# A change to a kernel

A Trainium2 kernel in raw Bass. Each change is traced through the code before it is run; then its result is given, and at the end why.

## The inputs

From the reference program:

~~~python
D_MODEL = 1024
BATCH = 1
SEQ = 1024
DEPTH = 1
RET_HEADS = 4
RET_QK_DIM = D_MODEL // RET_HEADS
RET_V_DIM = 2 * RET_QK_DIM
RET_QK_WIDTH = RET_HEADS * RET_QK_DIM
RET_V_WIDTH = RET_HEADS * RET_V_DIM
RET_CHUNK = 128
ROPE_BASE = 10000.0
LRU_WIDTH = D_MODEL
LRU_BLOCK = 256
LRU_BLOCKS = LRU_WIDTH // LRU_BLOCK
LRU_CONV = 4
LRU_C = 8.0
FFN_HIDDEN = ((8 * D_MODEL // 3 + 255) // 256) * 256
FFN_CONV = 3
NORM_EPS = 1e-6
GN_EPS = 1e-5
IN_SIZES = (RET_QK_WIDTH, RET_QK_WIDTH, RET_V_WIDTH, RET_V_WIDTH, LRU_WIDTH, LRU_WIDTH, D_MODEL, D_MODEL)
IN_WIDTH = sum(IN_SIZES)
SPLIT_POINTS = [int(v) for v in np.cumsum(IN_SIZES)[:-1]]
kernel_name = "hybrid_retention_rglru_convffn"
_drawn_inputs = setup_inputs
def setup_inputs(seed: int = 0) -> dict:
    key = jax.random.key(seed)
    ks = jax.random.split(key, 24)
    f = jnp.float32
    def nrm(k, shape, scale):
        return jax.random.normal(k, shape, f) * scale
    u = jax.random.uniform(ks[12], (DEPTH, LRU_WIDTH), f, 0.9, 0.999)
    a0 = u ** (1.0 / LRU_C)
    return {
        "x": nrm(ks[0], (BATCH, SEQ, D_MODEL), 1.0),
        "in_norm_g": 1.0 + nrm(ks[1], (DEPTH, D_MODEL), 0.02),
        "w_in": nrm(ks[2], (DEPTH, D_MODEL, IN_WIDTH), D_MODEL ** -0.5),
        "ret_gn_g": 1.0 + nrm(ks[3], (DEPTH, RET_V_WIDTH), 0.02),
        "w_ret_o": nrm(ks[4], (DEPTH, RET_V_WIDTH, D_MODEL), RET_V_WIDTH ** -0.5),
        "lru_conv_w": nrm(ks[5], (DEPTH, LRU_CONV, LRU_WIDTH), LRU_CONV ** -0.5),
        "lru_conv_b": nrm(ks[6], (DEPTH, LRU_WIDTH), 0.02),
        "lru_w_a": nrm(ks[7], (DEPTH, LRU_BLOCKS, LRU_BLOCK, LRU_BLOCK), LRU_BLOCK ** -0.5),
        "lru_b_a": nrm(ks[8], (DEPTH, LRU_BLOCKS, LRU_BLOCK), 0.02),
        "lru_w_i": nrm(ks[9], (DEPTH, LRU_BLOCKS, LRU_BLOCK, LRU_BLOCK), LRU_BLOCK ** -0.5),
        "lru_b_i": nrm(ks[10], (DEPTH, LRU_BLOCKS, LRU_BLOCK), 0.02),
        "lru_a_param": jnp.log(a0) - jnp.log1p(-a0),
        "w_rnn_o": nrm(ks[13], (DEPTH, LRU_WIDTH, D_MODEL), LRU_WIDTH ** -0.5),
        "w_out": nrm(ks[14], (DEPTH, D_MODEL, D_MODEL), D_MODEL ** -0.5),
        "ffn_norm_g": 1.0 + nrm(ks[15], (DEPTH, D_MODEL), 0.02),
        "w_up": nrm(ks[16], (DEPTH, D_MODEL, 2 * FFN_HIDDEN), D_MODEL ** -0.5),
        "ffn_conv_w": nrm(ks[17], (DEPTH, FFN_CONV, 2 * FFN_HIDDEN), FFN_CONV ** -0.5),
        "ffn_conv_b": nrm(ks[18], (DEPTH, 2 * FFN_HIDDEN), 0.02),
        "w_down": nrm(ks[19], (DEPTH, FFN_HIDDEN, D_MODEL), FFN_HIDDEN ** -0.5),
        "final_norm_g": 1.0 + nrm(ks[20], (D_MODEL,), 0.02),
    }
def setup_inputs(seed=0):
    import zlib
    import numpy as np
    out = dict(_drawn_inputs(seed))
    spreads = {}
    factors = {'in_norm_g': 3.117,
     'ret_gn_g': 8.0,
     'lru_b_a': 54.286,
     'lru_b_i': 40.632,
     'ffn_norm_g': 11.371,
     'ffn_conv_b': 11.302,
     'final_norm_g': 8.7,
     'lru_conv_b': 3.65}
    for name, (base, spread) in spreads.items():
        noise = np.random.default_rng([zlib.crc32(name.encode()), seed]).standard_normal(out[name].shape)
        drawn = base * np.exp(spread * noise) if base else spread * noise
        out[name] = __import__('jax').numpy.asarray(drawn.astype(out[name].dtype))
    for name, factor in factors.items():
        out[name] = (out[name] * factor).astype(out[name].dtype)
    return out
~~~

## The kernel

This version passes the check below. Parts that the changes do not touch are left out, as marked.

~~~python
import concourse.bass as bass
from concourse import mybir
F32 = mybir.dt.float32
F32R = mybir.dt.float32r
ALU = mybir.AluOpType
ACT = mybir.ActivationFunctionType
P = 128
D = 1024
S = 1024
KT = D // P
HALF = 512
HEADS = 4
CHUNK = 128
# ... lines 14 to 16 left out
BC = 256
BE = KT * BC
# ... lines 19 to 22 left out
KD = FFN // P // 2
# ... lines 24 to 37 left out
HI, LO = 0, 1
# ... lines 39 to 41 left out
LAST_PAIR = 19
# ... lines 43 to 45 left out
R_KT = HEADS * VD // P // 2
# ... lines 47 to 80 left out
def build(nc, a):
    ds = bass.ds
    top = [nc.sbuf_base + (-nc.sbuf_base) % 64]
    def at(name, shape, dt, offset):
        n = 4
        for x in shape[1:]:
            n *= x
        assert offset + n <= nc.sbuf_top, (name, offset + n - nc.sbuf_top)
        return nc.alloc_sbuf_tensor_at(name, shape, dt, offset=offset), offset + n
# ... lines 90 to 102 left out
    raw = fixed("raw", [P, 2, BE])
    WS = top[0]
    ws = fixed("ws", [P, 2, 2, BE], F32R)
    A = top[0] + (-top[0]) % 1024
    B = A + 64 * 1024
    C = B + 64 * 1024
    K1 = 1024
    x_in, e = at("x_in", [P, 4, D], F32, B)
    xn_in, _ = at("xn_in", [P, 4, D], F32, e)
    x_late, _ = at("x_late", [P, 4, D], F32, B + 48 * K1)
    xt1, _ = at("xt1", [P, KT, HALF], F32, B)
    c12f, _ = at("c12f", [P, 4, HALF], F32, C + 16 * K1 + 512)
    ones, e = at("ones", [P, P], F32, C)
    rsb, _ = at("rsb", [P, 4, P], F32, e)
    actv, _ = at("actv", [P, 2, 2, 2, 4, HALF], F32R, A)
    def ax(p, k, half, cols=slice(0, HALF)):
# ... lines 119 to 122 left out
    gws, _ = at("gws", [P, 2, 4 * BC], F32R, e)
    stg, _ = at("stg", [P, 2, S], F32, e)
    stage, _ = at("stage", [P, 2, 4 + S], F32, A21)
# ... lines 126 to 128 left out
    yr, _ = at("yr", [P, 2, 2, KT, HALF], F32R, B)
    xc, e = at("xc", [P, 2, 2, S], F32, B)
    gel, e = at("gel", [P, 2, 2, S], F32, e)
    xcs, _ = at("xcs", [P, 2, 2, S], F32R, e)
# ... lines 133 to 135 left out
    yacc, _ = at("yacc", [P, KT, S], F32, A)
    qkv, e = at("qkv", [P, 2, 1024], F32, A + 32 * K1)
# ... lines 138 to 140 left out
    def chunk_set(tag, e):
# ... lines 142 to 144 left out
        stt_, e = at("state" + tag, [P, 2, HALF], F32, e + K1)
# ... lines 146 to 148 left out
    state, state_s, ktm, sc, scs, on = chunk_set("", A)
    tr, _ = at("tr", [P, 4, 4, BC], F32, A21)
    wsr = [at(f"wsr{u}", [P, 2, 2, HALF], F32R, WS + 16 * u * K1)[0] for u in range(2)]
# ... lines 152 to 159 stand in the diff
    R0 = A + 112 * K1
    sc1, e = at("sc1", [P, 2, 4, HALF], F32R, B)
    sc3, e = at("sc3", [P, 2, 4, HALF], F32R, e)
    sc4, e = at("sc4", [P, 2, 4, HALF], F32R, e)
    sc2, e = at("sc2", [P, 2, 4, HALF], F32R, e)
    c3f, e = at("c3f", [P, 4, HALF], F32, B)
    c2f, e = at("c2f", [P, 4, HALF], F32, e)
    caf, e = at("caf", [P, 4, HALF], F32, B + 32 * K1)
    cbf, e = at("cbf", [P, 4, HALF], F32, e)
    xs, _ = at("xs", [P, 7, 2, 4, HALF], F32R, A)
    A11, A12, A22, S2, S1, S3, S4 = 0, 6, 4, 2, 5, 1, 3
    s3f, e = at("s3f", [P, 4, HALF], F32, A + 48 * K1)
    s1f, _ = at("s1f", [P, 4, HALF], F32, e)
    a22f, e = at("a22f", [P, 4, HALF], F32, R0)
    fst, _ = at("fst", [P, 2, 2, 4 + S], F32, e)
    t4x, _ = at("t4x", [P, 2, 4, P], F32R, e)
    a11f, e = at("a11f", [P, 4, HALF], F32, e + 8 * K1)
    a12f, e = at("a12f", [P, 4, HALF], F32, e + 512)
    gt, _ = at("gt", [P, 2, S], F32, R0)
    vt, _ = at("vt", [P, 2, S], F32, R0 + 24 * K1 + 512)
# ... lines 180 to 186 left out
    tq, _ = at("tq", [P, 4, BC], F32, A21 + 12 * K1)
# ... lines 188 to 192 left out
    sqr, _ = at("sqr", [P, 2, D], F32, WS + 22 * K1)
# ... lines 194 to 205 left out
    names = """alone const_in cs_in xt0 xt1 xt2 xt3 xt4 xt5 xt6 xt7 raw0 raw1 whi0 whi1 wsp0 wsp1 blk0 blk1 ini
        wa_in wa_hi wa_lo xt1_in xt1_f rb rb_ps
        ss_done std_done rs_done xn_done tr_ps nhi_done nsp_done
        a21_st a21_in job v_evac evac rope_st rot_done stage_free ost0 ost1 sto0 sto1 conv_st
        qr0 qr1 gr0 gr1 qhi qsp sc_ps sc_mk sc_hi sc_sp kt_ps km_hi km_done o_done u_ps t_done s_hi s_sp vhi vsp
        h_st h_eps h_ag h_std h_nb on_done ont_ps y_done tr_out0 tr_out1 tr_out2 tr_out3 r_cp acc
        sp_st rate xg0 xg1 x_hi x_sp gw_in gw_hi gw_sp gr_ps gi_ps gr_evac gi_evac tanh_done om_done sq_done l_st
        yr_done ysto0 ysto1 ys_in0 ys_in1 ys_hi ys_sp sg_in sg_used
        mx_in0 mx_in1 mx_in2 mx_in3 mx_mul mx_f mx_hi mx_sp x_re q_st q_hi o_act x1_done x1_st x1_st2 x1_st3
          a22_in xs_hi xs_lo  s2_f s1_f
        fraw0 fraw1 f_t13 f_t2 f_t4 f_hi f_lo f_pr f_u f_c tap0 tap1 conv_done g_silu a_mul h_st2
        dwr0 dwr1 dw_hi dw_lo dh_hi dh_lo d_b d_ps d_add tq_in tq_st tq_out
         """.split()
# ... lines 219 to 226 stand in the diff
            "tr_in0": ("wa_in", 16), "tr_in1": ("wa_hi", 1), "tr_in2": ("wa_lo", 3), "tr_in3": ("ini", 2),
            "sg_in1": ("v_evac", 36), "sg_in2": ("gw_sp", 5), "sg_in3": ("gi_evac", 20), "w_hi_a": ("ys_hi", 8),
# ... lines 229 to 232 left out
 "whole": ("wa_lo", 1), "neg_in": ("rb_ps", 1), "a12_in": ("rb", 4), "a11_in": ("q_hi", 4), "s4_f": ("nsp_done", 16), "s3_f": ("nhi_done", 16), "out_t": ("sp_st", 2), "out_done": ("const_in", 32)}
    def late_sem(name):
        return sem[late[name][0]]
    def late_count(name, n):
        return late_sem(name), late[name][1] + n
    raw_in, w_hi, w_split, blk = ([sem[n + "0"], sem[n + "1"]] for n in ("raw", "whi", "wsp", "blk"))
    ost_ready, stored = [sem["ost0"], sem["ost1"]], [sem["sto0"], sem["sto1"]]
    def load_block(sp_, pair, slot, first, second):
        sp_.wait_ge(w_split[slot], pair + 1)
        for dst, src in (first, second):
            sp_.dma_start(dst, src).then_inc(raw_in[slot], 16)
    def load_columns(sp_, pair, slot, w, col):
        r = raw[:, slot, :].rearrange("p (k c) -> p k c", k=KT)
# ... lines 246 to 250 left out
    def split_hi(act, pair, slot, n=BE):
        act.wait_ge(raw_in[slot], pair * 32 + 32)
        act.wait_ge(blk[slot], pair + 1)
        act.activation(ws[:, slot, HI, 0:n], raw[:, slot, 0:n], ACT.Copy).then_inc(w_hi[slot], 1)
    def split_lo(dve, pair, slot, n=BE):
        dve.wait_ge(w_hi[slot], pair + 1)
        dve.tensor_tensor(ws[:, slot, LO, 0:n], raw[:, slot, 0:n], ws[:, slot, HI, 0:n].bitcast(F32),
                          ALU.subtract).then_inc(w_split[slot], 1)
    def alone(eng):
        eng.sem_inc(sem["alone"], 1)
    def block_ready(pe, pair, slot):
        pe.wait_ge(w_split[slot], pair + 2)
# ... lines 263 to 265 left out
        pe.matmul(out, w(HI), x(HI), start=first, stop=False, skip_group_check=True)
        pe.matmul(out, w(HI), x(LO), start=False, stop=False, skip_group_check=True)
        return pe.matmul(out, w(LO), x(HI), start=False, stop=last, skip_group_check=True)
    def feature_jobs(pe, slot, src, bank0, before, done, around=None, late_first=False):
        w = ws[:, slot, :, :].rearrange("p a (k c) -> p a k c", k=KT)
        for job in range(4):
# ... lines 272 to 282 left out
    def norm_scale_act(act, src, t, ss_sem, std_sem, out, base=0):
# ... lines 284 to 287 left out
    def norm_apply_dve(dve, src, dst, t, std_sem, rs_sem, xn_sem, base=0):
# ... lines 289 to 291 left out
        dve.tensor_scalar(dst[:, t, :], src[:, t, :], rms_rs[:, t:t + 1], None, ALU.mult).then_inc(xn_sem, 1)
# ... lines 293 to 305 left out
    TOK = [slice(0, HALF), slice(HALF, 2 * HALF)]
# ... lines 307 to 332 left out
    def raw_half(u, cols):
        return raw_view(u)[:, :, cols].rearrange("p (h k) c -> p h k c", h=2)
    M0, M1 = slice(0, P), slice(P, 2 * P)
# ... lines 336 to 340 left out
    QK_COLS, V_COLS = slice(0, 2 * QK), slice(2 * QK, 2 * QK + VD)
    RNNO_JOBS = [(1, 0), (1, 1), (0, 0), (0, 1)]
    STEPS = [(h, j) for h in range(HEADS) for j in range(NCH)]
    def rnno_pair(n):
        return PAIR_RNNO + n // 2, n % 2
    def reto_at(i):
        p, c = divmod(i, 4)
        return p, c, slice(2 * c, 2 * c + 2)
    R_SUMS = [(name, c) for name in ("s3", "s2", "s1", "s4") for c in range(4)]
    def reto_summed(name, c):
        return R_SUMS.index((name, c)) + 1
    def mix_at(n):
# ... lines 353 to 363 stand in the diff
        p, c = divmod(i, len(D_TILES))
        return p, c, *D_TILES[c]
    def tiles_of(c):
        k0, n = D_TILES[c]
        return slice(k0, k0 + n)
    H_ORDER = [("s3", 0), ("s3", 1), ("s3", 2), ("s2", 0), ("s3", 3), ("s2", 1), ("s3", 4), ("s2", 2), ("s2", 3), ("s2", 4)]
    H_ORDER += [(n, c) for n in ("s1", "s4") for c in range(5)]
    def summed(name, c):
        return H_ORDER.index((name, c)) + 1
    block = nc.Block()
    with block:
        @block.sync
        def _(sp_):
# ... lines 377 to 397 left out
            def load_in(b):
# ... lines 399 to 402 left out
                if b < 2:
                    sp_.wait_ge(w_split[slot], pair + 1)
# ... lines 405 to 418 left out
            def load_tq(j):
                k, cols = j // 2, j % 2 * BC
# ... lines 421 to 426 left out
                for slot, r, n in ((0, 1, 1), (1, 0, 1), (2, 0, 0), (3, 1, 0)):
                    row, col = (r * KD + k) * P, n * HALF + cols
                    sp_.dma_start(tq[:, slot, :], w_dn[row:row + P, col:col + BC]).then_inc(sem["tq_in"], 16)
            w_to = a["w_ret_o"][0]
            def reto_pieces(j):
                k, cols, v = j // 2, j % 2 * BC, j % 4
# ... lines 433 to 437 left out
                for slot, r, n in ((0, 1, 1), (1, 0, 1), (2, 0, 0), (3, 1, 0)):
                    row, col = (r * R_KT + k) * P, n * HALF + cols
                    sp_.dma_start(tr[:, v, slot, :], w_to[row:row + P, col:col + BC]).then_inc(late_sem(f"tr_in{v}"), 16)
# ... lines 441 to 456 left out
            for n in range(LRU_BLOCKS):
# ... lines 458 to 469 left out
                for dst, row in ((xc, COL_XR), (gel, COL_GR)):
                    sp_.wait_ge(stored[0 if row == COL_XR else 1], 16 * (IN_PAIRS[0] + n + 1))
# ... lines 472 to 489 left out
            def chunk_load(r):
                h, j = STEPS[r]
                slot = r % 2
                if r == 0:
                    sp_.wait_ge(sem["job"], jobs_before(LAST_PAIR) + 5)
# ... lines 495 to 498 left out
                cols = slice(j * CHUNK, (j + 1) * CHUNK)
# ... lines 500 to 504 left out
            def gate_load(r):
                h, j = STEPS[r]
                slot, cols = r % 2, slice(j * CHUNK, (j + 1) * CHUNK)
# ... lines 508 to 511 left out
            def y_store(r):
                h, j = STEPS[r]
                slot, cols = r % 2, slice(j * CHUNK, (j + 1) * CHUNK)
                sp_.wait_ge(sem["y_done"], r + 1)
                sp_.dma_start(scr_yg[h * VD:(h + 1) * VD, cols].rearrange("(m p) c -> p m c", p=P), ych[:, slot, :, :]
                              ).then_inc(late_sem(f"yst{slot}"), 16)
            def sg_rows(n):
                return scr[ROW_MN + n * BC:ROW_MN + (n + 1) * BC, :].rearrange("(m p) s -> p m s", p=P)
            def sg_part(r):
                n, job = r // 8, r % 8 // 2
                half, m = RNNO_JOBS[job]
                cols = slice(half * HALF, (half + 1) * HALF)
# ... lines 524 to 527 left out
                sp_.dma_start(stg[:, m, cols], sg_rows(n)[:, m, cols]).then_inc(
                    late_sem(f"sg_in{job}") if job else sem["sg_in"], 16)
            def rnno_half(n, q):
# ... lines 531 to 533 left out
                sp_.wait_ge(w_split[slot], pair + 1)
                sp_.dma_start(r[:, 4 * q:4 * q + 4, :], v[:, 4 * q:4 * q + 4, n * BC:(n + 1) * BC]).then_inc(raw_in[slot], 16)
            def reto_w(i):
                p, c, k = reto_at(i)
                u, name = i % 2, D_W[p]
                if i < 2:
                    sp_.wait_ge(w_split[1], PAIR_RNNO + 3)
                else:
                    sp_.wait_ge(*late_count("rw_lo", i - 1))
                if name[0] == "t":
                    src = scr_q[{"t3": 0, "t1": 1, "t2": 2, "t4": 3}[name], k.start * P:k.stop * P, :]
                else:
                    row, col = (int(name[1]) - 1) * R_KT * P, (int(name[2]) - 1) * HALF
                    src = w_to[row + k.start * P:row + k.stop * P, col:col + HALF]
                sp_.dma_start(raw[:, 1, 2 * u * HALF:2 * (u + 1) * HALF].rearrange("p (k c) -> p k c", k=2),
                              src.rearrange("(k p) c -> p k c", p=P)).then_inc(late_sem(f"rwr{u}"), 16)
# ... lines 550 to 556 left out
            for slot in range(2):
                sp_.wait_ge(stored[slot], 16 * LAST_PAIR)
# ... lines 559 to 562 left out
            for r in range(2, 32):
# ... lines 564 to 566 left out
                if r >= 3:
                    y_store(r - 3)
# ... lines 569 to 575 left out
                if r == 27:
                    reto_w(0)
                    reto_w(1)
            sp_.wait_ge(sem["job"], jobs_before(PAIR_RNNO + 1) + 5)
            stored_y(8)
            reto_y(0, 1, 0, 0, 2, "y11a")
            reto_y(0, 1, 0, 2, 8, "y11b")
# ... lines 583 to 598 stand in the diff
                    stored_y(16)
                    sp_.wait_ge(*late_count("ry_lo", 14))
                    reto_y(0, 1, 1, 0, 4, "y12a")
# ... lines 602 to 612 stand in the diff
            sp_.dma_start(x1[:, 0:4, :], x_t[:, 0:4, :]).then_inc(sem["x_re"], 16)
            sp_.wait_ge(*late_count("rw_lo", R_CHUNKS))
            load_columns(sp_, *out_block(1), w_o, BC)
# ... lines 616 to 627 left out
            for u in range(2):
                sp_.wait_ge(w_split[u], PAIR_FFN + 1)
# ... lines 630 to 639 left out
            def down_w(i):
# ... lines 641 to 648 left out
                else:
                    row, col = (int(name[1]) - 1) * KD * P, (int(name[2]) - 1) * HALF
# ... lines 651 to 657 left out
            def down_x(half, n, name):
                cols = slice(n * HALF, (n + 1) * HALF)
                sp_.dma_start(xb[half][:, :, cols], x1_t[:, 4 * half:4 * half + 4, cols]).then_inc(late_sem(name), 16)
# ... lines 661 to 713 left out
        def _(pool):
# ... lines 715 to 729 left out
            def store_tq(j):
                k, cols = j // 2, j % 2 * BC
# ... lines 732 to 734 left out
            def reto_combine(j):
                k, cols, v = j // 2, j % 2 * BC, j % 4
                pool.wait_ge(*late_count(f"tr_in{v}", 64 * (j // 4 + 1)))
                pool.tensor_tensor(tr[:, v, 0:2, :], tr[:, v, 0:2, :], tr[:, v, 1:3, :], ALU.subtract).then_inc(late_sem("tr_st"), 1)
                pool.wait_ge(*late_count("tr_st", 3 * j + 1))
                pool.tensor_tensor(tr[:, v, 2, :], tr[:, v, 0, :], tr[:, v, 2, :], ALU.add).then_inc(late_sem("tr_st"), 1)
                pool.wait_ge(*late_count("tr_st", 3 * j + 2))
                pool.tensor_tensor(tr[:, v, 3, :], tr[:, v, 3, :], tr[:, v, 2, :], ALU.subtract).then_inc(late_sem("tr_st"), 1)
# ... lines 743 to 762 left out
            def lo_parts(r):
                slot = r % 2
                for hi, lo, c in (("qhi", "qsp", QK_COLS), ("vhi", "vsp", V_COLS)):
                    pool.wait_ge(sem[hi], r + 1)
                    pool.tensor_tensor(qkvs[:, slot, LO, c], qkv[:, slot, c], qkvs[:, slot, HI, c].bitcast(F32),
                                       ALU.subtract).then_inc(sem[lo], 1)
            def state_lo(h, j):
                slot = j % 2
                pool.wait_ge(sem["s_hi"], h * 7 + j + 1)
                pool.tensor_tensor(state_s[:, slot, LO, :, :], state[:, :, :], state_s[:, slot, HI, :, :].bitcast(F32),
                                   ALU.subtract).then_inc(sem["s_sp"], 1)
            store(LAST_PAIR, 0, rows(LAST_COL))
            lo_parts(0)
            lo_parts(1)
            store(LAST_PAIR, 1, rows(LAST_COL + BC))
            state_lo(0, 0)
            for r in range(2, 32):
                h, j = STEPS[r]
                lo_parts(r)
                if j:
                    state_lo(h, j - 1)
# ... lines 784 to 795 stand in the diff
                pool.dma_start(x1_rows[:, 2 * j:2 * j + 2, :], x1[:, 2 * j:2 * j + 2, :]).then_inc(
                    sem[("x1_st", "x1_st", "x1_st2", "x1_st3")[j]], 16)
# ... lines 798 to 802 left out
        def _(pe):
# ... lines 804 to 831 left out
                                last.then_inc(blk[slot] if half == 1 and m == 1 else sem["job"], 1)
            def in_product(b, q, u):
                early = isinstance(b, int) and b < 2
                if early and FIRST[q]:
                    pe.wait_ge(sem["evac"], FIRST_JOBS.index((u, BANKS[q])) + 1)
# ... lines 837 to 898 left out
                                last.then_inc(sem["job"], 1)
# ... lines 900 to 915 left out
            for slot in range(2):
                block_ready(pe, LAST_PAIR, slot)
# ... lines 918 to 922 left out
            def rnno_unit(unit):
                n, job, k = unit // 32, unit % 32 // KT, unit % KT
                pair, slot = rnno_pair(n)
                half, m = RNNO_JOBS[job]
                w = ws[:, slot, :, :].rearrange("p a (k c) -> p a k c", k=KT)
                if job == 0 and k == 0:
# ... lines 929 to 934 stand in the diff
                last = mm3(pe, ps[:, 6 + m, :], lambda p: w[:, p, k, m * P:(m + 1) * P], lambda p: yr[:, half, p, k, :],
                           k == 0, k == KT - 1)
                if k == KT - 1:
                    last.then_inc(sem["job"] if job < 3 else blk[slot], 1)
# ... lines 939 to 944 left out
            def scores(r):
# ... lines 946 to 949 left out
                else:
                    pe.wait_ge(sem["evac"], 12)
# ... lines 952 to 972 left out
            def update(r):
# ... lines 974 to 979 left out
                else:
                    pe.wait_ge(sem["evac"], 13)
# ... lines 982 to 1006 left out
            def reto_free(p, t):
# ... lines 1008 to 1013 left out
                else:
                    pe.wait_ge(sem["acc"], 3 + t // 2)
            def reto(i, tiles):
                p, c, _ = reto_at(i)
# ... lines 1018 to 1041 left out
            for m in range(8):
                pair, slot = out_block(m)
                block_ready(pe, pair, slot)
                if m % 4 == 0:
                    pe.wait_ge(sem["mx_sp"], 8 + 2 * m)
                if m == 0:
                    pe.wait_ge(sem["acc"], 6)
                if m == 2:
                    pe.wait_ge(sem["acc"], 10)
# ... lines 1051 to 1060 left out
                    last.then_inc(blk[slot] if job else sem["job"], 1)
                if m == 4:
                    pe.wait_ge(sem["xn_done"], 8)
                    pe.wait_ge(sem["acc"], 10)
# ... lines 1065 to 1106 left out
            def part(b, q, u, around=None, w=None):
# ... lines 1108 to 1169 left out
        def _(act):
# ... lines 1171 to 1205 left out
                    act.wait_ge(sem["job"], jobs_before(pair) + 3 * slot + job + 1)
                else:
                    act.wait_ge(blk[slot], pair + 2)
            def evac_job(i, slot, job, func, base):
                half, m = (1 - job // 2 if (i, slot) == (LAST_PAIR, 1) else job // 2), job % 2
                if i == FIRST_PAIR and job < 3:
                    act.wait_ge(sem["job"], FIRST_JOBS.index((slot, job)) + (0 if (slot, job) == (1, 2) else 1))
                else:
                    job_wait(i, slot, job)
                act.activation(ost[:, slot, m, half * HALF:(half + 1) * HALF], ps[:, 4 * slot + job, :],
                               func).then_inc(sem["evac"], 1)
                if job == 3:
                    act.wait_ge(sem["evac"], FIRST_JOBS.index((slot, 3)) + 1 if i == FIRST_PAIR else base + 4 * slot + 4)
                    act.sem_inc(ost_ready[slot], 1)
# ... lines 1220 to 1325 left out
                        act.wait_ge(sem["job"], jobs_before(i) + 4 * half + t + 1)
# ... lines 1327 to 1381 left out
            act.wait_ge(stored[0], LAST_PAIR * 16)
# ... lines 1383 to 1415 left out
            def reto_w_hi(i):
# ... lines 1417 to 1422 left out
                act.activation(wsr[u][:, HI, :, :], raw[:, 1, 2 * u * HALF:2 * (u + 1) * HALF].rearrange("p (k c) -> p k c", k=2), ACT.Copy
# ... lines 1424 to 1436 left out
            act.wait_ge(stored[1], LAST_PAIR * 16)
            for job in range(2):
                evac_job(LAST_PAIR, 1, job, ACT.Sigmoid, 8)
# ... lines 1440 to 1447 stand in the diff
                act.wait_ge(sem["kt_ps"], r + 1)
                act.activation(ktm[:, slot, HI, :], ps[:, 1, 0:QK], ACT.Copy).then_inc(sem["km_hi"], 1)
# ... lines 1450 to 1462 left out
                if j == 3 and h < 3:
                    pair, s_ = rnno_pair(h + 1)
                    act.wait_ge(raw_in[s_], pair * 32 + 32)
                    act.wait_ge(blk[s_], pair + 1)
                    act.activation(ws[:, s_, HI, 0:BE // 2], raw[:, s_, 0:BE // 2], ACT.Copy).then_inc(late_sem("w_hi_a"), 1)
                if j == 5 and h < 3:
                    pair, s_ = rnno_pair(h + 1)
                    act.activation(ws[:, s_, HI, BE // 2:], raw[:, s_, BE // 2:], ACT.Copy).then_inc(w_hi[s_], 1)
# ... lines 1471 to 1478 left out
            def reto_copy(p):
                half, n = ((1, 0), (0, 0), (1, 1), (0, 1))[p]
                act.wait_ge(*late_count("r_b", 4 * p + 4))
                for q in range(2):
                    act.activation(yacc[:, 4 * n + 2 * q:4 * n + 2 * q + 2, half * HALF:(half + 1) * HALF],
                                   ps[:, D_BANK[p] + 2 * q:D_BANK[p] + 2 * q + 2, :], ACT.Copy).then_inc(sem["r_cp"], 1)
            def mixed_hi(n):
                half, t = mix_at(n)
# ... lines 1487 to 1495 stand in the diff
                if i in (5, 9, 13, 17):
                    reto_copy(i // 4 - 1)
                for n in MIXED_HI.get(i, ()):
# ... lines 1499 to 1711 left out
        def _(dve):
# ... lines 1713 to 1756 left out
                    dve.wait_ge(sem["job"], jobs_before(pair) + 3 * slot + job + 1)
                else:
                    dve.wait_ge(blk[slot], pair + 2)
            def conv(dst, src, taps, w_col, b_col, st, st_count):
                for q in range(taps):
                    tap = taps - 1 - q
                    s_ = src[:, 4 - q:4 - q + S]
# ... lines 1764 to 1811 left out
            def rotary(b, half):
                u, n = in_pair(b)[1], 2 * IN_KIND[:b].count("qk") + (1 - half)
                t, cols = ost[:, u, :, TOK[half]], TOK[half]
# ... lines 1815 to 1901 left out
            for b in range(IN_BLOCKS):
# ... lines 1903 to 1918 left out
                else:
                    for slot in range(2):
                        dve.sem_inc(w_split[slot], IN_BLOCKS // 2)
# ... lines 1922 to 1954 left out
            for q, f in ((3, -8.0), (4, 4.0), (5, 8.0)):
                dve.tensor_scalar(sp[:, q, :], sp[:, 7, :], f, None, ALU.mult).then_inc(sem["rate"], 1)
            for n in range(LRU_BLOCKS):
# ... lines 1958 to 1961 left out
                dve.tensor_tensor(gws[:, LO, :], graw[:, :], gws[:, HI, :].bitcast(F32), ALU.subtract).then_inc(
                    sem["gw_sp"], 1)
                dve.wait_ge(sem["x_hi"], n + 1)
                dve.tensor_tensor(xcs[:, LO, :, :], xc[:, u, :, :], xcs[:, HI, :, :].bitcast(F32),
                                  ALU.subtract).then_inc(sem["x_sp"], 1)
# ... lines 1967 to 1971 left out
                dve.scalar_tensor_tensor(out=ri[:, 0, :, :], in0=th[:, :, :], scalar=1.0, in1=ri[:, 0, :, :],
                                         op0=ALU.add, op1=ALU.mult).then_inc(sem["om_done"], 1)
# ... lines 1974 to 1980 left out
                dve.tensor_tensor(gel[:, u, :, :], gel[:, u, :, :], th[:, :, :], ALU.mult).then_inc(sem["yr_done"], 1)
            i = LAST_PAIR
            for slot in range(2):
                split_after(split_lo, dve, i, slot)
                for t in range(4 * slot, 4 * slot + 4):
                    dve.wait_ge(sem["ys_hi"], t + 1)
                    dve.tensor_tensor(yr[:, :, LO, t, :], stg[:, t % 2, :].rearrange("p (h c) -> p h c", h=2),
                                      yr[:, :, HI, t, :].bitcast(F32), ALU.subtract).then_inc(sem["ys_sp"], 1)
            def rnno_gated(q):
# ... lines 1990 to 1992 left out
                cols = slice(half * HALF, (half + 1) * HALF)
# ... lines 1994 to 2000 left out
                dve.tensor_tensor(ost[:, slot, m, cols], stg[:, m, cols], ps[:, 6 + m, :], ALU.mult).then_inc(sem["sg_used"], 1)
# ... lines 2002 to 2004 left out
            def stats(r):
                h, j = STEPS[r]
                slot = r % 2
                dve.wait_ge(sem["o_done"], r + 1)
                dve.bn_stats(hn[:, slot, 0:6], ps[:, 2, :]).then_inc(sem["h_st"], 1)
                if j == 0:
                    dve.tensor_copy(eps_gn, con[:, h + CON["eps"]:h + CON["eps"] + 1]).then_inc(sem["h_eps"], 1)
                    dve.wait_ge(sem["h_eps"], h + 1)
                dve.wait_ge(sem["h_st"], r + 1)
                dve.bn_aggr(hn[:, slot, 6:8], hn[:, slot, 0:6]).then_inc(sem["h_ag"], 1)
            def coefficients(r):
                slot = r % 2
                dve.wait_ge(sem["h_std"], r + 1)
                dve.reciprocal(hn[:, slot, 11:12], hn[:, slot, 9:10]).then_inc(late_sem("h_rs"), 1)
                dve.wait_ge(*late_count("h_rs", r + 1))
                dve.tensor_scalar(hn[:, slot, 12:13], hn[:, slot, 6:7], hn[:, slot, 11:12], -1.0,
                                  ALU.mult, ALU.mult).then_inc(sem["h_nb"], 1)
            def gate(r):
# ... lines 2023 to 2027 left out
                dve.tensor_tensor(ych[:, slot, :, :], ps[:, 5, :].rearrange("p (m c) -> p m c", m=4), gch[:, slot, :, :],
                                  ALU.mult).then_inc(sem["y_done"], 1)
            def reto_w_lo(i):
                u = i % 2
                dve.wait_ge(*late_count("rw_hi", i + 1))
                dve.tensor_tensor(wsr[u][:, LO, :, :], raw[:, 1, 2 * u * HALF:2 * (u + 1) * HALF].rearrange("p (k c) -> p k c", k=2),
                                  wsr[u][:, HI, :, :].bitcast(F32), ALU.subtract).then_inc(late_sem("rw_lo"), 1)
            def reto_y_lo(i):
                p, c, k = reto_at(i)
                u, q = i % 2, (0, 1, 1, 0, 2, 1, 0)[p]
# ... lines 2038 to 2043 stand in the diff
                dve.wait_ge(sem["sc_ps"], r + 1)
                if r >= 2:
                    dve.wait_ge(sem["sc_sp"], r - 1)
                dve.scalar_tensor_tensor(out=sc[:, slot, :], in0=ps[:, 0, slot * P:(slot + 1) * P],
                                         scalar=con[:, h + CON["unchunk"]:h + CON["unchunk"] + 1], in1=mask[:, :],
                                         op0=ALU.mult, op1=ALU.mult).then_inc(sem["sc_mk"], 1)
# ... lines 2050 to 2052 left out
                dve.tensor_tensor(ktm[:, slot, LO, :], ps[:, 1, 0:QK], ktm[:, slot, HI, :].bitcast(F32),
                                  ALU.subtract).then_inc(sem["km_done"], 1)
                dve.wait_ge(sem["sc_hi"], r + 1)
                dve.tensor_tensor(scs[:, slot, LO, :], sc[:, slot, :], scs[:, slot, HI, :].bitcast(F32),
                                  ALU.subtract).then_inc(sem["sc_sp"], 1)
                if r >= 2 and r % 2 == 0:
                    rnno_gated(r // 2 - 1)
# ... lines 2060 to 2065 stand in the diff
                    dve.wait_ge(sem["u_ps"], h * 7 + j + 1)
                    if j:
                        for m in range(2):
                            last = dve.scalar_tensor_tensor(out=state[:, m, :], in0=state[:, m, :],
                                                            scalar=con[:, h + CON["chunk"]:h + CON["chunk"] + 1],
                                                            in1=ps[:, 3 + m, :], op0=ALU.mult, op1=ALU.add)
# ... lines 2072 to 2095 stand in the diff
                                         "s1": (0, 1, 0, ALU.add, None), "s4": (1, 0, 1, ALU.subtract, "y12")}[name]
                k = slice(2 * c, 2 * c + 2)
                if loaded:
# ... lines 2099 to 2102 left out
            def reto_add(p, half, n):
                dve.wait_ge(*late_count("r_b", 4 * p + 4))
                dve.wait_ge(sem["r_cp"], 8)
                cols = slice(half * HALF, (half + 1) * HALF)
                for q in range(2):
# ... lines 2108 to 2125 stand in the diff
                reto_y_lo(i)
                for q in R_SUM_AT.get(i, ()):
                    reto_sum(*R_SUMS[q])
                if i == 21:
                    reto_add(4, 0, 0)
# ... lines 2131 to 2160 stand in the diff
            mixed_lo(8)
# ... lines 2162 to 2176 stand in the diff
            def out_add(m, job):
                pair, slot = out_block(m)
                if job:
                    dve.wait_ge(blk[slot], pair + 2)
                else:
                    dve.wait_ge(sem["job"], jobs_before(PAIR_OUT) + m + 1)
                t = 4 * (m // 4) + 2 * job
                o = x1[:, t:t + 2, (m % 4) * BC:(m % 4 + 1) * BC]
                dve.tensor_tensor(o, o, ps[:, out_bank(m, job), :].rearrange("p (t c) -> p t c", t=2),
                                  ALU.add).then_inc(sem["x1_done"], 1)
            def norm2(t):
                norm_apply_dve(dve, x1, xn1, t, sem["std_done"], sem["rs_done"], sem["xn_done"], KT)
            def s_lo(slot, src, c, count):
                dve.wait_ge(sem["xs_hi"], count)
                k = slice(2 * c, 2 * c + 2)
                dve.tensor_tensor(xs[:, slot, LO, k, :], src[:, k, :], xs[:, slot, HI, k, :].bitcast(F32),
                                  ALU.subtract).then_inc(sem["xs_lo"], 1)
# ... lines 2194 to 2233 left out
            def combine_s3(k):
                dve.wait_ge(sem["tr_ps"], 16 + k + 1)
                dve.scalar_tensor_tensor(out=s3f[:, k, :], in0=ps[:, (4, 5, 2, 3)[k], :], scalar=neg_g[:, k:k + 1],
                                         in1=a11f[:, k, :], op0=ALU.mult, op1=ALU.add).then_inc(late_sem("s3_f"), 1)
# ... lines 2238 to 2246 left out
            for c in range(2):
# ... lines 2248 to 2250 left out
                dve.tensor_tensor(a22f[:, k, :], a22f[:, k, :], s3f[:, k, :], ALU.subtract).then_inc(sem["s2_f"], 1)
            for c in range(2):
                k = slice(2 * c, 2 * c + 2)
                dve.wait_ge(sem["s2_f"], c + 1)
                dve.tensor_tensor(s1f[:, k, :], a11f[:, k, :], a22f[:, k, :], ALU.add).then_inc(sem["s1_f"], 1)
# ... lines 2256 to 2260 left out
            def add_c11(b, u):
                dve.wait_ge(sem["f_pr"], produced(b, 1) + W_P)
                dve.wait_ge(sem["f_u"], copied(b, U_P1) + W_U)
                dve.tensor_tensor(fst[:, u, 0, 4:4 + HALF], ps[:, 4 * u + 1, :], ub[:, U_P1, :], ALU.add).then_inc(sem["f_c"], 1)
            def add_c22_c21(b, u):
                dve.wait_ge(sem["f_u"], copied(b, U_U2) + W_U)
                dve.tensor_tensor(fst[:, u, 1, 4 + HALF:], ub[:, U_U2, :], ub[:, U_P5, :], ALU.add).then_inc(sem["f_c"], 1)
                dve.tensor_tensor(fst[:, u, 0, 4 + HALF:], ps[:, 4 * u + 3, :], ub[:, U_U2, :], ALU.add).then_inc(sem["f_c"], 1)
            def add_c12(b, u):
                dve.wait_ge(sem["f_pr"], produced(b, 6) + W_P)
                dve.tensor_tensor(fst[:, u, 1, 4:4 + HALF], ps[:, 4 * u + 2, :],
                                  u1x if isinstance(b, int) and b == 1 else ub[:, U_U1, :], ALU.add).then_inc(sem["f_c"], 1)
            def conv_tap(b, u, m, q):
# ... lines 2274 to 2279 left out
                dve.scalar_tensor_tensor(out=dst, in0=src, scalar=prm[:, ds(c * 3 + (2 - q + PRM["fconv_w"]), 1)],
                                         in1=dst, op0=ALU.mult, op1=ALU.add).then_inc(
                    sem["tap1" if q == 1 else "conv_done"], 1)
            def multiply(g):
                dve.wait_ge(sem["g_silu"], g * 2 + 2)
                dve.wait_ge(sem["conv_done"], g * 4 + 4)
                dve.tensor_tensor(vt[:, :, :], vt[:, :, :], gt[:, :, :], ALU.mult).then_inc(sem["a_mul"], 1)
# ... lines 2287 to 2291 left out
            for c in range(2):
                k = slice(2 * c, 2 * c + 2)
                dve.tensor_tensor(a12f[:, k, :], a12f[:, k, :], a22f[:, k, :], ALU.subtract).then_inc(late_sem("s4_f"), 1)
# ... lines 2295 to 2383 left out
            def add_down(p, half, n, loaded):
                dve.wait_ge(sem["d_b"], len(D_TILES) * (p + 1))
                dve.wait_ge(*late_count(loaded, 16))
                cols = slice(n * HALF, (n + 1) * HALF)
# ... lines 2388 to 2504 left out
~~~

## The check

Each version is built for the chip and then run in the instruction-level simulator with its race detector on. The run must end, and the outputs must be finite and agree with the reference within bounds. A version can fail by a data race, a semaphore race, a deadlock, NaN or inf, wrong values, a read of memory that it has not written, or a refusal by the build. The simulator fills memory that was never written with NaN and refuses most reads of bytes that still belong to an earlier tile. The race detector takes semaphore waits and drains, with what follows from them, as order. Queue order serves between TensorE's matmuls and transposes, except in the row-tile case below; on another engine it does not order a compute instruction's write after an earlier compute instruction's read, whatever the distance. It also counts as data races, when nothing orders them, two engines on one PSUM bank and 32-partition quadrant, reads included; two matmuls from different row tiles of one tiling mode into one bank and quadrant; and two Pool instructions in which different Q7 cores both read or both write the same 16 partitions, the cores being counted from each operand's start partition. A wait on an engine's compute instruction covers its earlier compute instructions. Most reads of SBUF or PSUM bytes last written under another tensor's name are refused, padding included.

## Change 1, to the kernel above

~~~diff
--- before.py
+++ after.py
@@ -152,8 +152,8 @@
     ysr = [at(f"ysr{u}", [P, 2, 2, HALF], F32R, WS + (16 * u + 8) * K1)[0] for u in range(2)]
     yq = [at(f"yq{q}", [P, R_KT, HALF], F32, o)[0] for q, o in enumerate((B + 48 * K1, B + 32 * K1, B))]
     mix, _ = at("mix", [P, 2, KT, S], F32R, A + 32 * K1)
-    msg, e = at("msg", [P, 4, HALF], F32, C)
-    mrb, e = at("mrb", [P, 4, HALF], F32, e)
+    msg, e = at("msg", [P, 6, HALF], F32, C)
+    mrb, e = at("mrb", [P, 6, HALF], F32, e)
     mxf, e = at("mxf", [P, 2, HALF], F32, e)
     x1, _ = at("x1", [P, KT, D], F32, B + 32 * K1)
     xn1, _ = at("xn1", [P, KT, D], F32, A)
@@ -219,8 +219,8 @@
     sem = {n: nc.alloc_semaphore(n) for n in names}
     fraw, dwr = ([sem[n + "0"], sem[n + "1"]] for n in ("fraw", "dwr"))
     late = {"h22a": ("xt0", 16), "h22b": ("xt1", 16), "h22c": ("xt2", 16), "h22d": ("xt3", 16), "h11a": ("xt4", 16),
-            "h11b": ("xt5", 16), "h11c": ("xt6", 16), "h11d": ("xt7", 16), "h12a": ("mx_in0", 128), "h12b": ("mx_in1", 128),
-            "h12c": ("mx_in2", 128), "h21a": ("mx_in3", 128), "h21b": ("gr0", 256), "h21c": ("gr1", 256),
+            "h11b": ("xt5", 16), "h11c": ("xt6", 16), "h11d": ("xt7", 16), "h12a": ("mx_in0", 96), "h12b": ("mx_in1", 96),
+            "h12c": ("mx_in2", 64), "h21a": ("mx_in3", 0), "h21b": ("gr0", 256), "h21c": ("gr1", 256),
             "x_bk0": ("xg0", 64), "x_bk1": ("xg1", 64), "x_bk2": ("ys_in0", 64), "x_bk3": ("ys_in1", 64),
             "g_in": ("cs_in", 32), "d_s": ("rate", 3),
             "yst0": ("stage_free", 8), "yst1": ("conv_st", 25), "tr_st": ("xt1_f", 8), "h_rs": ("xt1_in", 64),
@@ -353,11 +353,12 @@
         return (0, n) if n < 8 else (1, (n - 4) % 8)
     def mix_acc(n):
         return n // 2 + 1 if n < 12 else n - 5
-    def mix_load(eng, n):
-        half, t = mix_at(n)
-        cols = slice(half * HALF, (half + 1) * HALF)
+    def mix_load(eng, g):
+        half, t = mix_at(2 * g)
+        cols, slots = slice(half * HALF, (half + 1) * HALF), slice(2 * (g % 3), 2 * (g % 3) + 2)
         for dst, src, row in ((msg, scr, ROW_MR), (mrb, scr_r, 0)):
-            eng.dma_start(dst[:, n % 4, :], src[row + t * P:row + (t + 1) * P, cols]).then_inc(sem[f"mx_in{n % 4}"], 16)
+            eng.dma_start(dst[:, slots, :], src[row + t * P:row + (t + 2) * P, cols].rearrange("(m p) c -> p m c", p=P)
+                          ).then_inc(sem[f"mx_in{g % 3}"], 16)
     def out_bank(m, job):
         return 2 * (m % 2) + job + (4 if m < 2 else 0)
     def down_at(i):
@@ -583,16 +584,17 @@
             gate_load(31)
             y_store(29)
             stored_y(14)
+            reto_w(2)
             reto_y(1, 0, 1, 0, 2, "y22a")
+            y_store(30)
+            reto_w(3)
             reto_y(1, 0, 1, 2, 8, "y22b")
-            reto_w(2)
-            y_store(30)
+            y_store(31)
             sp_.wait_ge(blk[1], PAIR_RNNO + 3)
             reto_y(2, 0, 0, 0, 4, "y21a")
             reto_y(2, 0, 0, 4, 8, "y21b")
-            reto_w(3)
-            y_store(31)
             w_o = a["w_out"][0]
+            MIX_AT = (10, 12, 15)
             for i in range(4, R_CHUNKS):
                 reto_w(i)
                 if i == 14:
@@ -602,11 +604,11 @@
                 if i == 16:
                     sp_.wait_ge(*late_count("ry_lo", 16))
                     reto_y(0, 1, 1, 4, 8, "y12b")
-                if i == 18:
+                if i == 10:
                     for slot in range(2):
                         sp_.wait_ge(stored[slot], 16 * PAIR_OUT)
-                    for n in range(4):
-                        mix_load(sp_, n)
+                if i in MIX_AT:
+                    mix_load(sp_, MIX_AT.index(i))
                 if i == 20:
                     load_columns(sp_, *out_block(0), w_o, 0)
             sp_.wait_ge(*late_count("ry_lo", R_CHUNKS - 4))
@@ -784,12 +786,6 @@
                 if h and j == 4:
                     store_rnno(h - 1)
             store_rnno(HEADS - 1)
-            for n in range(16):
-                half, t = mix_at(n)
-                pool.wait_ge(sem[f"mx_in{n % 4}"], 32 * (n // 4 + 1))
-                pool.wait_ge(sem["acc"], mix_acc(n))
-                pool.tensor_tensor(msg[:, n % 4, :], msg[:, n % 4, :], yacc[:, t, half * HALF:(half + 1) * HALF],
-                                   ALU.mult).then_inc(sem["mx_mul"], 1)
             x1_rows = scr_x1.rearrange("(t p) d -> p t d", p=P)
             for j in range(4):
                 pool.wait_ge(sem["x1_done"], x1_count(2 * j))
@@ -929,6 +925,8 @@
                     block_ready(pe, pair, slot)
                 if unit == 0:
                     pe.wait_ge(sem["ys_sp"], KT + 2)
+                    pe.wait_ge(sem["evac"], 15)
+                if n == 0 and job == 1 and k == 0:
                     pe.wait_ge(sem["evac"], 16)
                 if k == 0 and 4 * n + job >= 2:
                     pe.wait_ge(sem["sg_used"], 4 * n + job - 1)
@@ -1440,8 +1438,7 @@
             for r in range(2):
                 qk_hi(r)
                 v_hi(r)
-            for job in range(2, 4):
-                evac_job(LAST_PAIR, 1, job, ACT.Sigmoid, 8)
+                evac_job(LAST_PAIR, 1, 2 + r, ACT.Sigmoid, 8)
             for r in range(32):
                 h, j = STEPS[r]
                 slot = r % 2
@@ -1487,9 +1484,9 @@
                 act.wait_ge(sem["mx_f"], n + 1)
                 act.activation(mix[:, HI, t, half * HALF:(half + 1) * HALF], mxf[:, n % 2, :],
                                ACT.Copy).then_inc(sem["mx_hi"], 1)
-                if n < 12:
-                    mix_load(act, n + 4)
-            MIXED_HI = {23: (0, 1), 24: (2, 3), 25: (4,), 26: (5, 6), 27: (7,)}
+                if n in (1, 3, 5, 7, 9):
+                    mix_load(act, n // 2 + 3)
+            MIXED_HI = {23: (0, 1), 24: (2,), 25: (3,), 26: (4, 5), 27: (6, 7)}
             for i in range(2, R_CHUNKS):
                 reto_w_hi(i)
                 reto_y_hi(i)
@@ -2038,6 +2035,17 @@
                 dve.wait_ge(*late_count("ry_hi", i + 1))
                 dve.tensor_tensor(ysr[u][:, LO, :, :], yq[q][:, k, :], ysr[u][:, HI, :, :].bitcast(F32),
                                   ALU.subtract).then_inc(late_sem("ry_lo"), 1)
+            RNNO_LO_AT = {5: (0, 1), 7: (1, 4)}
+            def rnno_w_lo(h, j):
+                pair, s_ = rnno_pair(h + 1)
+                q0, q1 = RNNO_LO_AT[j]
+                dve.wait_ge(*late_count("w_hi_a", h + 1))
+                if q1 > 2:
+                    dve.wait_ge(w_hi[s_], pair + 1)
+                cols = slice(q0 * BE // 4, q1 * BE // 4)
+                last = dve.tensor_tensor(ws[:, s_, LO, cols], raw[:, s_, cols], ws[:, s_, HI, cols].bitcast(F32), ALU.subtract)
+                if q1 == 4:
+                    last.then_inc(w_split[s_], 1)
             for r in range(32):
                 h, j = STEPS[r]
                 slot = r % 2
@@ -2060,6 +2068,8 @@
                 if r:
                     stats(r - 1)
                     coefficients(r - 1)
+                if h < 3 and j in RNNO_LO_AT:
+                    rnno_w_lo(h, j)
                 if j < 7:
                     if r:
                         dve.wait_ge(sem["s_sp"], h * 7 + j)
@@ -2072,24 +2082,14 @@
                     else:
                         last = dve.tensor_copy(state[:, :, :], ps[:, 3:5, :])
                     last.then_inc(sem["t_done"], 1)
-                if j in (3, 5) and h < 3:
-                    s_ = rnno_pair(h + 1)[1]
-                    part = slice(0, BE // 2) if j == 3 else slice(BE // 2, BE)
-                    if j == 3:
-                        dve.wait_ge(*late_count("w_hi_a", h + 1))
-                    else:
-                        dve.wait_ge(w_hi[s_], rnno_pair(h + 1)[0] + 1)
-                    last = dve.tensor_tensor(ws[:, s_, LO, part], raw[:, s_, part], ws[:, s_, HI, part].bitcast(F32), ALU.subtract)
-                    if j == 5:
-                        last.then_inc(w_split[s_], 1)
             reto_w_lo(0)
             reto_y_lo(0)
             rnno_gated(15)
             gate(30)
+            stats(31)
+            coefficients(31)
             reto_w_lo(1)
             reto_y_lo(1)
-            stats(31)
-            coefficients(31)
             gate(31)
             def reto_sum(name, c):
                 dst, x, y, op, loaded = {"s3": (2, 0, 2, ALU.subtract, "y21"), "s2": (1, 1, 2, ALU.subtract, None),
@@ -2108,18 +2108,24 @@
                     t, bank = slice(4 * n + 2 * q, 4 * n + 2 * q + 2), D_BANK[p] + 2 * q
                     dve.tensor_tensor(yacc[:, t, cols], yacc[:, t, cols], ps[:, bank:bank + 2, :], ALU.add
                                       ).then_inc(sem["acc"], 1)
+            def gated_ret(n):
+                half, t = mix_at(n)
+                dve.wait_ge(sem[f"mx_in{n // 2 % 3}"], 32 * (n // 6 + 1))
+                dve.wait_ge(sem["acc"], mix_acc(n))
+                dve.tensor_tensor(msg[:, n % 6, :], msg[:, n % 6, :], yacc[:, t, half * HALF:(half + 1) * HALF],
+                                  ALU.mult).then_inc(sem["mx_mul"], 1)
             def mixed(n):
                 dve.wait_ge(sem["mx_mul"], n + 1)
                 if n >= 2:
                     dve.wait_ge(sem["mx_sp"], n - 1)
-                dve.tensor_tensor(mxf[:, n % 2, :], msg[:, n % 4, :], mrb[:, n % 4, :], ALU.add).then_inc(sem["mx_f"], 1)
+                dve.tensor_tensor(mxf[:, n % 2, :], msg[:, n % 6, :], mrb[:, n % 6, :], ALU.add).then_inc(sem["mx_f"], 1)
             def mixed_lo(n):
                 half, t = mix_at(n)
                 cols = slice(half * HALF, (half + 1) * HALF)
                 dve.wait_ge(sem["mx_hi"], n + 1)
                 dve.tensor_tensor(mix[:, LO, t, cols], mxf[:, n % 2, :], mix[:, HI, t, cols].bitcast(F32),
                                   ALU.subtract).then_inc(sem["mx_sp"], 1)
-            R_SUM_AT = {3: (0, 1), 4: (2, 3), 5: (4, 5), 6: (6,), 7: (7,), 8: (8,), 9: (9,), 10: (10,), 11: (11,),
+            R_SUM_AT = {4: (0, 1), 5: (2, 3), 6: (4, 5), 7: (6, 7), 8: (8,), 9: (9,), 10: (10,), 11: (11,),
                         17: (12,), 18: (13,), 19: (14,), 20: (15,)}
             for i in range(2, R_CHUNKS):
                 reto_w_lo(i)
@@ -2131,30 +2137,40 @@
                 elif i == 22:
                     reto_add(4, 0, 1)
                 elif i == 23:
+                    gated_ret(0)
+                    gated_ret(1)
                     mixed(0)
                     mixed(1)
+                elif i == 24:
                     mixed_lo(0)
-                elif i == 24:
+                    mixed_lo(1)
+                    gated_ret(2)
+                    gated_ret(3)
                     mixed(2)
-                    mixed_lo(1)
+                elif i == 25:
+                    reto_add(5, 1, 1)
                     mixed(3)
                     mixed_lo(2)
-                elif i == 25:
-                    reto_add(5, 1, 1)
+                elif i == 26:
                     mixed_lo(3)
+                    gated_ret(4)
+                    gated_ret(5)
                     mixed(4)
-                elif i == 26:
                     mixed(5)
+                elif i == 27:
                     mixed_lo(4)
+                    mixed_lo(5)
+                    gated_ret(6)
+                    gated_ret(7)
                     mixed(6)
-                    mixed_lo(5)
-                elif i == 27:
                     mixed(7)
-                    mixed_lo(6)
-                    mixed_lo(7)
             def reto_last(t):
                 dve.wait_ge(*late_count("r_ps", t + 1))
                 dve.tensor_tensor(yacc[:, t, HALF:], yacc[:, t, HALF:], ps[:, t, :], ALU.add).then_inc(sem["acc"], 1)
+            mixed_lo(6)
+            mixed_lo(7)
+            gated_ret(8)
+            gated_ret(9)
             mixed(8)
             mixed(9)
             split_lo(dve, *out_block(0))
@@ -2162,15 +2178,24 @@
             mixed_lo(9)
             for t in range(4):
                 reto_last(t)
+            gated_ret(10)
+            gated_ret(11)
             mixed(10)
             mixed(11)
             mixed_lo(10)
             split_lo(dve, *out_block(1))
+            gated_ret(12)
+            gated_ret(13)
             mixed(12)
             mixed_lo(11)
-            for n in range(13, 16):
-                mixed(n)
-                mixed_lo(n - 1)
+            mixed(13)
+            mixed_lo(12)
+            gated_ret(14)
+            gated_ret(15)
+            mixed(14)
+            mixed_lo(13)
+            mixed(15)
+            mixed_lo(14)
             mixed_lo(15)
             dve.tensor_scalar(neg_g[:, :], prm[:, PRM["ffn_g"]:PRM["ffn_g"] + KT], -1.0, None, ALU.mult).then_inc(
                 late_sem("neg_in"), 1)
~~~

### Trace

1. The diff, hunk by hunk:
 - `msg`, `mrb` grow from 4 to 6 slots at C, so `mxf` moves.
 - `late`: h12a, h12b, h12c, h21a bases become 96, 96, 64, 0.
 - `mix_load(eng, g)` loads two tiles per DMA into slots 2*(g%3), on `mx_in{g%3}`.
 - SP: `reto_w(2)`, `reto_w(3)`, `y_store(30)`, `y_store(31)` move; mix loads are issued at i=10, 12, 15.
 - Pool loses the multiply loop.
 - PE: the `evac` 16 wait splits into 15 at unit 0 and 16 at job 1.
 - ACT: evacuations of jobs 2 and 3 interleave with `qk_hi`/`v_hi`; mix loads follow odd n; `MIXED_HI` changes.
 - DVE: `rnno_w_lo` runs at j=5 and 7; `stats(31)`/`coefficients(31)` come earlier; `gated_ret` is added; `R_SUM_AT` and the mixed order change.

2. Space. Each slot is 2 KiB, so `msg` is C..C+12K, `mrb` C+12K..C+24K, `mxf` C+24K..C+28K. R0 = A+112K = C-16K; `a22f` ends at C-8K, `fst` is 16448 bytes and ends at C+8K+64, `a11f` ends at C+24K+64, `a12f` at C+32K+576. These already fit, so C+28K fits. Do older users of C+20K..C+28K remain live? The exact offsets of `gws`, `stg`, `tr` depend on lines left out. `stg` is last read by `rnno_gated(15)`, whose product is stored; SP's `wait_ge(stored[slot], 16 * PAIR_OUT)` is still ahead of `mix_load(0)` at i=10. For `tr`, the deciding line is left out.

3. Load counts. Groups 0,3,6 use mx_in0: 3 × 32 = 96. Groups 1,4,7: 96 on mx_in1. Groups 2,5: 64 on mx_in2. mx_in3: 0. All match `late`. `gated_ret(n)` waits 32*(n//6+1): n=0 is 32 on mx_in0; n=8 (g=4) is 64 on mx_in1; n=14 (g=7) is 96 on mx_in1. Both DMAs of a group share a semaphore, but the wait asks the full 32. Could a later group fill an earlier wait? Group g+3 is issued only after `mx_f` of group g, which follows that wait.

4. Shapes and tiles. `mix_at(2g)`: g=3 gives (0,6), g=4 gives (1,4), g=6 gives (1,0), g=7 gives (1,2). The second tile is t+1 in the same half, as `mix_at(2g+1)` gives. The blocking sits on the DRAM side with (m p) to p m c; the SBUF slice is [128,2,512]. Legal.

5. Slot reuse. ACT at n=1 issues g=3 into slots 0,1 after `wait_ge(sem["mx_f"], 2)`, so `mixed(0)` and `mixed(1)` have read them. n=5 issues g=5 into slots 4,5, last read by `mixed(5)`. n=9 issues g=7 into slots 2,3, holding n=8,9. The `mx_f` waits order these.

6. Is `yacc` ready in `gated_ret`? n=0..7 need acc 1..4, given by the adds at i=21,22; n=8..11 need 5,6, from i=25; n=12..15 need 7..10, from the four `reto_last`. Each precedes on the DVE queue, and the acc wait supplies the completion order. Pool's dropped waits were mx_in and acc; both are in `gated_ret`. Pool's next printed use waits on x1_done.

7. The `mxf` ping-pong, hunting a deadlock. DVE i=23: mixed 0,1; ACT 23: hi 0,1. DVE 24: lo 0, lo 1, mixed(2) with mx_sp 1 met; ACT 24: hi 2. DVE 25: mixed(3) needs mx_sp 2, met; lo(2); ACT 25: hi 3. DVE 26: lo 3, mixed 4 (needs 3), mixed 5 (needs 4); ACT 26: hi 4,5. DVE 27: lo 4,5, `gated_ret(6)` needs g=3, issued at ACT 23; mixed 6,7 need 5,6. ACT 27: hi 6,7. After the loop lo 6,7, then mixed 8,9 need 7,8. `gated_ret(8)` needs g=4, issued after hi(3). Tail: mixed(13) needs mx_sp 12, given by lo(11); mixed(15) needs 14, given by lo(13). `gated_ret(14)` needs g=7, after hi(9), which waits on mixed(9) only. No cycle; ACT's later queue order is left out, but DVE's order of mixed and split calls relative to it is kept.

8. PE `evac`. Slot 1 jobs 0..3 raise evac to 13..16 and read banks 4..7. rnno job 0 has m=0, bank 6, freed at 15. Job 1 has m=1, bank 7, guarded by 16 at its k=0. Bank 5, used by the transposed output, is freed at 14, below 15. No bank conflict.

9. ACT evacuation of job 2 before `qk_hi(1)`: would PE need `qk_hi(1)` before finishing job 2? The PE lines around LAST_PAIR are left out; the printed lines show no such dependence. Pool's `lo_parts(1)` only waits a little longer, and `store(LAST_PAIR, 1, ...)` follows it.

10. `rnno_w_lo`. BE=2048. At j=5, columns 0..512, under w_hi_a h+1 (ACT wrote 0..1024 at j=3). At j=7, 512..2048 under w_hi pair+1 too. The whole block is covered, and w_split rises once, on the last instruction. Is j=7 too late? `rnno_gated(q)` runs at r=2q+2, so head h+1's units are needed from about r=8(h+1), after DVE r=8h+7. For h=2 the split is at r=23; `reto_w(0)` at r=27 waits PAIR_RNNO+3. The SP `rnno_half` placement is left out. LO's old readers are covered by ACT's `blk` wait before w_hi_a.

11. SP moves. `reto_w(2)` waits rw_lo 1, from `reto_w_lo(0)` after the r loop; its input was loaded at r=27 and gate loads through 31 are already issued. `reto_w(3)` waits rw_lo 2, now after `coefficients(31)`, which needs ACT's h_std 32. In the old order DVE finished `reto_w_lo(1)` before `stats(31)`, so ACT must have issued `reto_w_hi(1)` without waiting for std(31); neither that nor std(31) needs the moved DVE instruction. y_store(31) follows `gate(31)`; y22b is issued before that wait. y21 still follows the `blk[1]` wait, and it reads token half 0 where stores 30, 31 write token half 1.

12. `R_SUM_AT` keeps order 0..15. Sums 0..3 move later to i=4,5; s2 c0,c1 move to i=6, c2 to 7, c3 stays at 7. s2 overwrites yq1 whose chunk c is read at i=4+c; c3 directly after `reto_y_lo(7)` is the tightest, and that spot is unchanged; the wait lines there are left out. First user of s2 is i=8, later than 7, so no stall cycle.

13. `gated_ret` writes `msg` in place; `mixed(n)` waits mx_mul n+1 before reading it, so the DVE read-after-write has a semaphore, as the Trainium skill's VectorE page demands. mrb arrival follows from the same mx_in wait.

14. Weighing. No printed line gives a fault. The riskiest new access is `mix_load(0)` at i=10 into the enlarged region at C, closed for `stg` by the `stored` waits; the remainder depends on unprinted overlaps. Next is the j=7 split, closed by PE needing it only from the next head. The forecast is a pass.

Verdict before the run: it passes the check (chance of passing: 80 in 100).

### Result

The version passed the check. It also gave the right result on a Trainium2 chip.

## Why change 1 passed

A near version failed with a data race:

~~~text
RaceCondition: Single-core race (core 0)
WRITE(mix_102) without proper synchronization with prior op WRITE(msg_103) that updates mx_in0 to 48, but this WRITE only waited on mx_in0 >= 32. The prior op is SDMA packets on HWDGE queue of Activation (qActDynamicHW) engines 0,1,2,3,4,5,6,7,8,9,10,11,12,13,14,15 (#0 on engine 0).
Prior Instruction I-10066 : ACT DMACopy out=[dt.float32@msg_103_set:[[4096, 128], [512, 2], [1, 512]]] in=[dt.float32@scr_set+8913408:[[1024, 128], [131072, 2], [1, 512]]] queue=qActDynamicHW mode=Copy oob_is_err=True cce_op=AluOpType.bypass single_packet=False ant_dge_precooked=True  update:S[mx_in0]+=16
[cut]
~~~

From that version to this one (the hunks that bear on the fault; 2 others are left out):

~~~diff
--- before.py
+++ after.py
@@ -153,7 +153,7 @@
     yq = [at(f"yq{q}", [P, R_KT, HALF], F32, o)[0] for q, o in enumerate((B + 48 * K1, B + 32 * K1, B))]
     mix, _ = at("mix", [P, 2, KT, S], F32R, A + 32 * K1)
-    msg, _ = at("msg", [P, 8, HALF], F32, B + 16 * K1)
-    mrb, e = at("mrb", [P, 8, HALF], F32, C)
-    mxf, e = at("mxf", [P, 4, HALF], F32, e)
+    msg, e = at("msg", [P, 6, HALF], F32, C)
+    mrb, e = at("mrb", [P, 6, HALF], F32, e)
+    mxf, e = at("mxf", [P, 2, HALF], F32, e)
     x1, _ = at("x1", [P, KT, D], F32, B + 32 * K1)
     xn1, _ = at("xn1", [P, KT, D], F32, A)
@@ -356,8 +356,8 @@
     def mix_load(eng, g):
         half, t = mix_at(2 * g)
-        cols, slots = slice(half * HALF, (half + 1) * HALF), slice(2 * g % 8, 2 * g % 8 + 2)
+        cols, slots = slice(half * HALF, (half + 1) * HALF), slice(2 * (g % 3), 2 * (g % 3) + 2)
         for dst, src, row in ((msg, scr, ROW_MR), (mrb, scr_r, 0)):
             eng.dma_start(dst[:, slots, :], src[row + t * P:row + (t + 2) * P, cols].rearrange("(m p) c -> p m c", p=P)
-                          ).then_inc(sem[f"mx_in{g % 4}"], 16)
+                          ).then_inc(sem[f"mx_in{g % 3}"], 16)
     def out_bank(m, job):
         return 2 * (m % 2) + job + (4 if m < 2 else 0)
@@ -1483,8 +1483,8 @@
                 half, t = mix_at(n)
                 act.wait_ge(sem["mx_f"], n + 1)
-                act.activation(mix[:, HI, t, half * HALF:(half + 1) * HALF], mxf[:, n % 4, :],
+                act.activation(mix[:, HI, t, half * HALF:(half + 1) * HALF], mxf[:, n % 2, :],
                                ACT.Copy).then_inc(sem["mx_hi"], 1)
-                if n in (1, 3, 5, 7):
-                    mix_load(act, n // 2 + 4)
+                if n in (1, 3, 5, 7, 9):
+                    mix_load(act, n // 2 + 3)
             MIXED_HI = {23: (0, 1), 24: (2,), 25: (3,), 26: (4, 5), 27: (6, 7)}
             for i in range(2, R_CHUNKS):
@@ -2111,18 +2111,18 @@
             def gated_ret(n):
                 half, t = mix_at(n)
-                dve.wait_ge(sem[f"mx_in{n // 2 % 4}"], 32 * (n // 8 + 1))
+                dve.wait_ge(sem[f"mx_in{n // 2 % 3}"], 32 * (n // 6 + 1))
                 dve.wait_ge(sem["acc"], mix_acc(n))
-                dve.tensor_tensor(msg[:, n % 8, :], msg[:, n % 8, :], yacc[:, t, half * HALF:(half + 1) * HALF],
+                dve.tensor_tensor(msg[:, n % 6, :], msg[:, n % 6, :], yacc[:, t, half * HALF:(half + 1) * HALF],
                                   ALU.mult).then_inc(sem["mx_mul"], 1)
             def mixed(n):
                 dve.wait_ge(sem["mx_mul"], n + 1)
-                if n >= 4:
-                    dve.wait_ge(sem["mx_sp"], n - 3)
-                dve.tensor_tensor(mxf[:, n % 4, :], msg[:, n % 8, :], mrb[:, n % 8, :], ALU.add).then_inc(sem["mx_f"], 1)
+                if n >= 2:
+                    dve.wait_ge(sem["mx_sp"], n - 1)
+                dve.tensor_tensor(mxf[:, n % 2, :], msg[:, n % 6, :], mrb[:, n % 6, :], ALU.add).then_inc(sem["mx_f"], 1)
             def mixed_lo(n):
                 half, t = mix_at(n)
                 cols = slice(half * HALF, (half + 1) * HALF)
                 dve.wait_ge(sem["mx_hi"], n + 1)
-                dve.tensor_tensor(mix[:, LO, t, cols], mxf[:, n % 4, :], mix[:, HI, t, cols].bitcast(F32),
+                dve.tensor_tensor(mix[:, LO, t, cols], mxf[:, n % 2, :], mix[:, HI, t, cols].bitcast(F32),
                                   ALU.subtract).then_inc(sem["mx_sp"], 1)
             R_SUM_AT = {4: (0, 1), 5: (2, 3), 6: (4, 5), 7: (6, 7), 8: (8,), 9: (9,), 10: (10,), 11: (11,),
~~~

It holds because `msg` no longer lies inside `mix`. `mix` starts at `A + 32 * K1` and takes 64 KiB, so it spans B-32K to B+32K, with its LO half from B. C is B+64K. Here `msg` is at C to C+12K, `mrb` ends at C+24K and `mxf` at C+28K, all outside it.

The near version put `msg` at `B + 16 * K1` with eight slots, B+16K to B+32K: exactly LO tiles 4 to 7. Slots 0 and 1 share bytes with LO tile 4. ACT reloaded them with group 4 at n=1. Group 0 had raised `mx_in0` to 32, so group 4's first DMA raises it to 48, as the message says. Its destination step 4096 = 8 × 512 and `[512, 2]` match. The other side is likely `mixed_lo(4)`, half 0, tile 4, which writes slot 0's bytes having waited only for 32 in `gated_ret(0)`; `gated_ret(8)`, the wait for 64, stands later in the order printed above.

The message's rule: a write needs a wait that covers the earlier DMA write to the same bytes. The passing version removes the shared bytes; reuse among its own six slots is held by `act.wait_ge(sem["mx_f"], n + 1)` before each reload.

The trace in hindsight. Steps 3, 5 and 7 closed slot reuse, the counts and the `mxf` order; they recount correctly. No step compared `msg` with `mix`, the overlap that broke the near version.

Step 2 is false: "`a11f` ends at C+24K+64, `a12f` at C+32K+576". `fst, _` and `t4x, _` do not advance `e`, so `a11f` ends at C+8K and `a12f` at C+16K+512. Thus "so C+28K fits" did not follow; the clean build settles the space.

Steps 2 (`tr`), 7 (ACT's later queue order), 9, 10, 11 and 12 leaned on left-out lines; step 11's token halves for `reto_y` were a guess. The simulator pass settles those races and hangs for the checker, and the chip gave right values.

To carry over. When a staging buffer is resized or moved in a hand-placed layout, work out its byte range against every buffer written while its reloads are in flight, the consumer's output included, and not only against older users.
